# A change to a kernel

A Trainium2 kernel in raw Bass. Each change is traced through the code before it is run; then its result is given, and at the end why.

## The inputs

From the reference program:

~~~python
D_MODEL = 1024
BATCH = 1
SEQ = 256
DEPTH = 2
CHUNK = 64
N_A_LAYERS = DEPTH // 2
N_B_LAYERS = DEPTH - N_A_LAYERS
EPS = 1e-6
MA_HEADS = 8
MA_QK = 64
MA_V = D_MODEL // MA_HEADS
MA_CONV = 4
MA_QK_COLS = 2 * MA_HEADS * MA_QK
MA_PROJ = MA_QK_COLS + 2 * D_MODEL + 2 * MA_HEADS
SB_HEADS = 16
SB_DIM = D_MODEL // SB_HEADS
SB_BLOCK = 128
PEER_HEADS = 8
PEER_NKEYS = 128
PEER_EXPERTS = PEER_NKEYS * PEER_NKEYS
PEER_QDIM = 256
PEER_TOPK = 16
PEER_BLOCK = 128
N_EVEN = (DEPTH + 1) // 2
N_ODD = DEPTH // 2
DIFF_HEADS = 4
DIFF_QK_DIM = 64
DIFF_V_DIM = 2 * DIFF_QK_DIM
ATTN_Q_BLOCK = 128
MOBA_HEADS = 4
MOBA_HEAD_DIM = 128
MOBA_BLOCK = 256
MOBA_TOPK = 3
MOBA_Q_CHUNK = 64
DIFF_QK_W = DIFF_HEADS * 2 * DIFF_QK_DIM
DIFF_V_W = DIFF_HEADS * DIFF_V_DIM
MOBA_W = MOBA_HEADS * MOBA_HEAD_DIM
HY_IN_W = 2 * DIFF_QK_W + DIFF_V_W + 3 * MOBA_W
HY_MIX_W = DIFF_V_W + MOBA_W
GLA_HEADS = 4
GLA_K_W = D_MODEL // 2
GLA_V_W = D_MODEL
GLA_DK = GLA_K_W // GLA_HEADS
LN_EPS = 1e-5
def setup_inputs(seed=0):
    out = dict(first_inputs(seed))
    for name, value in second_inputs(seed + 1).items():
        if name != "x":
            out[name + "_2"] = value
    return out
def setup_inputs(seed=0):
    import zlib
    import numpy as np
    out = dict(_drawn_inputs(seed))
    spreads = {}
    factors = {'ada_b': 3.009,
     'norm_mix_g': 5.918,
     'norm_ffn_g': 4.028,
     'ma_hnorm_g': 7.322,
     'kv_ada_b': 8.0,
     'kv_norm_g': 7.892,
     'k_norm_g': 8.0,
     'sb_q_norm_g': 8.0,
     'diff_lambda_2': 2.998,
     'diff_subln_2': 30.19,
     'gla_b_gate_2': 8.0,
     'gla_norm_2': 26.594}
    for name, (base, spread) in spreads.items():
        noise = np.random.default_rng([zlib.crc32(name.encode()), seed]).standard_normal(out[name].shape)
        drawn = base * np.exp(spread * noise) if base else spread * noise
        out[name] = jnp.asarray(drawn.astype(out[name].dtype))
    for name, factor in factors.items():
        out[name] = (out[name] * factor).astype(out[name].dtype)
    return out
~~~

## The kernel

This version passes the check below. Parts that the changes do not touch are left out, as marked.

~~~python
import math
import numpy as np
import concourse.bass as bass
from concourse import mybir
from concourse.alu_op_type import AluOpType as ALU
from contextlib import ExitStack
D = 1024
T = 256
TB = T // 128
RING = 4
SPLITS = 3
EPS = 1e-6
# ... lines 13 to 22 left out
FIRST = {}
POS, ADA_POS, KINDS, BOUNDS = [], [], [], []
for _name, _pattern, _n in SEGMENTS:
    FIRST[_name] = len(POS)
# ... lines 27 to 30 left out
ADA_ROWS = len(ADA_POS) // 8
SPLIT_TURNS = (0, 1, 2, 4, 5, 6, 7, 8)
NORMS = {"mix0": (0, 0, 1), "ffn0": (1, 3, 4), "kv": (2, 8, 9), "mix1": (3, 6, 7), "ffn1": (4, 11, 12)}
LN_TURNS = {6: 0, 7: 1, 8: 2}
# ... lines 35 to 49 left out
def build(nc, io, out):
# ... lines 51 to 57 left out
    with ctx:
        def sem(name):
            return ctx.enter_context(nc.semaphore(name))
        def sbuf(name, shape, dtype=fp32):
            return ctx.enter_context(nc.sbuf_tensor(name, shape, dtype))
        ring = sbuf("weight_ring", [128, RING, D])
        x = sbuf("x", [128, TB, D])
        ident = sbuf("ident", [128, 128])
        iota = sbuf("iota", [128, 128])
        stat = sbuf("stat", [128, 256])
        wsplit = sbuf("weight_split", [128, SPLITS, 2, D], fp32r)
        hTsplit = sbuf("hT_split", [128, 2, 8, T], fp32r)
        hidden = sbuf("hidden_split", [128, 3, 2, T], fp32r)
        mods = sbuf("mods", [128, ADA_ROWS, 8])
# ... lines 72 to 79 stand in the diff
        tok = arena[:, 3 * D:5 * D].rearrange("p (a n) -> p a n", a=TB)
        COMMON = 5 * D
        normed_low = arena[:, 0:2 * D].rearrange("p (c t) -> p c t", t=T)
        normed_tok = arena[:, 3 * D:5 * D].rearrange("p (c t) -> p c t", t=T)
        HIGH, REST = 0, 1
# ... lines 85 to 107 left out
        after_dve = Chain(dve, "dve_step_done")
# ... lines 109 to 114 left out
        mods_in = sem("mods_in")
# ... lines 116 to 134 left out
        turned = sem("turned")
        turned_out = sem("turned_out")
        high_ready = sem("weight_high_ready")
        split_ready = sem("weight_split_ready")
        x_split_ready = sem("hT_split_ready")
# ... lines 140 to 146 left out
        def passes(out_, stationary, moving, start, stop):
            order = ((HIGH, HIGH), (HIGH, REST), (REST, HIGH))
            for n, (s_part, m_part) in enumerate(order):
                mm = pe.matmul(out_, stationary(s_part), moving(m_part), start=start and n == 0, stop=stop and n == 2,
                               skip_group_check=True)
            return mm
        def refilled(eng, n):
            pos = POS[n - 1] + RING
            eng.wait_ge(tile_full[slot(pos)], full(pos))
        def high(n, i=0, step=1):
            d = stride(POS, n, step, 2) if not isinstance(i, int) else 0
            act.wait_ge(tile_full[slot(POS[n])], i * (16 * d // RING) + full(POS[n]))
            if n >= SPLITS:
                act.wait_ge(tiles_used, i * step + (n - SPLITS + 1))
            act.activation(wsplit[:, n % SPLITS, HIGH, :], ring[:, slot(POS[n]), :], ACT.Copy).then_inc(high_ready, 1)
# ... lines 162 to 164 left out
        def rest(eng, n, i=0, step=1):
            eng.wait_ge(high_ready, i * step + (n + 1))
            w = wsplit[:, n % SPLITS]
            eng.tensor_tensor(w[:, REST, :], ring[:, slot(POS[n]), :], w[:, HIGH, :].bitcast(fp32), ALU.subtract).then_inc(split_ready, 1)
        def rests_pool(n0, count):
            if n0:
                pool.wait_ge(split_ready, n0)
                refilled(pool, n0)
# ... lines 173 to 180 stand in the diff
                    pe.wait_ge(split_ready, n0 + c + 1)
                w = wsplit[:, (n0 + c) % SPLITS]
                for b in range(TB) if tb is None else (tb,):
                    for half in range(2):
                        mm = passes(ps[:, bank + 2 * b + half, :], lambda part: rows_of(part, c)[:, b * 128:(b + 1) * 128],
                                    lambda part: w[:, part, half * 512:(half + 1) * 512], c == 0, c == 7)
# ... lines 187 to 202 left out
        def lin_cols(n, dst, i=0, step=1, turn=None, split=None):
            pe.wait_ge(split_ready, i * step + (n + 1))
# ... lines 205 to 211 left out
        def gate_w(part):
            return hidden[:, 0, part, 0:128].rearrange("p (c g) -> p c g", c=8)
        def gate_w_act(src):
            act.activation(gate_w(HIGH), src, ACT.Copy).then_inc(gate_w_high, 1)
        def gate_w_dve(n, src):
            dve.wait_ge(gate_w_high, n + 1)
            dve.tensor_tensor(gate_w(REST), src, gate_w(HIGH).bitcast(fp32), ALU.subtract).then_inc(gate_w_ready, 1)
# ... lines 219 to 226 stand in the diff
        def turn_pe(n, src):
            for g in range(4):
                tb, cg = divmod(g, 2)
                if cg == 0 and n in X_TURNS:
                    pe.wait_ge(x_ready if tb else x_half, X_TURNS[n])
                elif cg == 0:
                    pe.wait_ge(src_ready, src_count(n) + tb + 1)
                if g == 0 and n >= 1:
# ... lines 235 to 254 stand in the diff
            for g in range(4):
                tb, cg = divmod(g, 2)
                if cg == 0:
                    hold_pe(between if tb else ahead, bank if tb else ahead_bank)
                if cg == 0 and n in X_TURNS:
                    pe.wait_ge(x_ready if tb else x_half, X_TURNS[n])
                elif cg == 0 and n != 3:
                    pe.wait_ge(src_ready, src_count(n) + tb + 1)
                if g == 0 and n >= 1:
                    pe.wait_ge(turned_out, 4 * n)
                for q in range(4):
                    c = 4 * cg + q
# ... lines 267 to 297 stand in the diff
        var = stat[:, 2:4]
        std = stat[:, 4:6]
        rstd = stat[:, 6:8]
        def sqrt_table_act():
            act.activation(stat[:, 8:9], ident[:, 0:1], ACT.Sqrt)
        def rms_act(k, n0=None):
# ... lines 304 to 307 left out
            def root(tb):
                act.wait_ge(rms_var, 2 * k + tb + 1)
                act.activation(std[:, tb:tb + 1], var[:, tb:tb + 1], ACT.Sqrt).then_inc(rms_std, 1)
# ... lines 311 to 330 left out
        def rows_done(k, tb, done_tiles):
            if tb:
                dve.wait_ge(tiles_used, done_tiles)
# ... lines 334 to 340 left out
        def residual_dve(k, gate_k, gate, done_tiles, n0, rms=None, bank=0):
# ... lines 342 to 347 left out
            rows_done(k, 1, done_tiles)
            after_dve(gated_dve(1, gate, bank))
            if rms is not None:
                rms_var_dve(rms, 0)
            add_dve(1)
            if rms is not None:
# ... lines 354 to 368 stand in the diff
            rows_done(4 + k, tb, done_tiles)
            y = ps[:, bank + 2 * tb:bank + 2 * tb + 2, :].rearrange("p a b -> p (a b)")
# ... lines 371 to 377 left out
            after_dve(dve.reciprocal(rstd[:, tb:tb + 1], std[:, tb:tb + 1]))
        def ln_unit_dve(k, tb):
# ... lines 380 to 393 stand in the diff
            dve.wait_ge(rows_in, 16 * 2 * (k + 1))
# ... lines 395 to 424 left out
        def mod_sum_pe(row, acc, bank, i=0):
# ... lines 426 to 431 left out
        def mod_out_dve(row, bank, i=0):
# ... lines 433 to 435 left out
        def scale_dve(norm):
            k, _, scale = NORMS[norm]
# ... lines 438 to 440 left out
        def gate_spread_pe(k, bank):
            row = GATE_ROW[k]
            pe.wait_ge(mod_ready, row + 1)
            for c in range(8):
                mm = pe.matmul(ps[:, bank + c // 4, (c % 4) * 128:(c % 4 + 1) * 128], mods[:, row, c:c + 1].broadcast_to([128, 128]), ident[:],
                               start=True, stop=True)
            mm.then_inc(gate_spread, 1)
        def gate_act(k, bank, dst):
            act.wait_ge(gate_spread, k + 1)
            act.activation(dst, ps[:, bank:bank + 2, :].rearrange("p a b -> p (a b)"), ACT.Copy).then_inc(gate_ready, 1)
# ... lines 451 to 453 left out
        def dense_pe(n0, n, jbefore, turn_n):
# ... lines 455 to 476 left out
            def turn(i, first):
# ... lines 478 to 516 left out
        def dense_dve(n0, n, jbefore, pbefore, factor):
# ... lines 518 to 532 left out
            def step(j, p1, p2, i, wait, ps_=None):
# ... lines 534 to 554 left out
        ml_wg, ml_bif, ml_conv_w = ml(8, 16), ml(2, parts=8), ml(8, 4)
# ... lines 556 to 558 left out
        ml_i, ml_f, ml_lnf, ml_F, ml_u, ml_M, ml_sum, ml_nm = (ml(T, parts=8) for _ in range(8))
# ... lines 560 to 569 left out
        ml_par, ml_gates, ml_fabs, ml_exp, ml_ln, ml_M_r, ml_msum, ml_nm_ready, ml_M_out, ml_M_in = (sem("mlstm_" + s) for s in (
# ... lines 571 to 578 left out
        ML_T = FIRST["mlstm"]
        ML_O = FIRST["mlstm_out"]
        QK_BANK = (4, 5, 0, 1, 2, 3, 4, 5)
        def mlstm_pool():
# ... lines 583 to 585 left out
            for dst, src in ((ml_wg, io["ml_wg"]), (ml_bif, io["ml_bif"]), (ml_conv_w, io["ml_conv_w"]), (ml_mask, io["ml_mask"]),
                             (ml_sel, io["ml_sel"]), (ml_pick, io["ml_pick"]), (ml_hnorm, io["ml_hnorm"])):
                pool.dma_start(dst, src).then_inc(ml_par, 16)
            rests_pool(ML_T, 3)
            pool.wait_ge(ml_M_r, 1)
            pool.dma_start(ml_rows.rearrange("(h t) -> h t", t=T), ml_M).then_inc(ml_M_out, 16)
            for n in range(ML_T + 3, ML_T + 5):
# ... lines 593 to 605 stand in the diff
                for c in range(8):
                    chunk_split(0, c)
                    mm = passes(ps[0:8, 6 + g, 0:T], lambda part: gate_w(part)[:, c, 8 * g:8 * g + 8], lambda part: hTsplit[:, part, c, :],
                                c == 0, c == 7)
            mm.then_inc(ml_gates, 1)
            for c in range(8):
                if c >= 6:
                    pe.wait_ge(ml_conv, c - 5)
                lin_cols(ML_T + c, ps[:, QK_BANK[c], 0:T])
            pe.wait_ge(ml_conv, 6)
            def scores(h):
# ... lines 617 to 688 left out
        def mlstm_act():
# ... lines 690 to 703 left out
            def silu(c):
# ... lines 705 to 708 left out
                else:
                    act.wait_ge(ml_ones_set, 1)
                    for odd in range(2):
                        p = slice(64 * odd, 64 * odd + 64)
                        step = act.activation(ml_keys[p, 2 * (c - 4) + odd, :], y[p], ACT.Silu)
# ... lines 714 to 726 left out
            def decay(h):
# ... lines 728 to 730 left out
                for at, src, lo, tb in ((0, ml_arg, 0, 0), (128, ml_Mb, 128, 0), (T, ml_arg, 128, 1)):
                    step = act.activation(ml_e[:, h % 2, at:at + 128], src[:, h, lo:lo + 128], ACT.Exp, scale=-1.0, bias=ml_cols[:, tb, h:h + 1])
# ... lines 733 to 750 left out
            for h in range(8):
# ... lines 752 to 757 left out
                act.activation(ml_th[:, h % 2], ps[:, 6 + h % 2, 0:T], ACT.Tanh, scale=0.5).then_inc(ml_th_r, 1)
# ... lines 759 to 773 left out
        def mlstm_dve():
# ... lines 775 to 783 left out
            dve.wait_ge(mods_in, 16 * 3)
# ... lines 785 to 787 left out
            norm_turn_dve(0, normed_low)
            dve.wait_ge(ml_par, 16 * 7)
            gate_w_dve(0, ml_wg)
            dve.wait_ge(ml_gates, 1)
            dve.wait_ge(ml_ones_set, 3)
            after_dve(dve.tensor_scalar(ml_i, ps[0:8, 6, 0:T], ml_bif[:, 0:1], None, ALU.add))
            after_dve(dve.tensor_scalar(ml_f, ps[0:8, 7, 0:T], ml_bif[:, 1:2], None, ALU.add))
            dve.scalar_tensor_tensor(out=ml_lnf, in0=ml_f, scalar=-1.0, in1=ml_f, op0=ALU.mult, op1=ALU.max).then_inc(ml_fabs, 1)
            after_dve(dve.tensor_scalar(ml_hnorm, ml_hnorm, 0.5, None, ALU.mult))
            dve.wait_ge(ml_ln, 1)
            after_dve(dve.scalar_tensor_tensor(out=ml_f, in0=ml_f, scalar=0.0, in1=ml_lnf, op0=ALU.min, op1=ALU.subtract))
            after_dve(dve.tensor_tensor_scan(ml_F, ml_one, ml_f, 0.0, ALU.mult, ALU.add))
            after_dve(dve.tensor_tensor(ml_u, ml_i, ml_F, ALU.subtract))
# ... lines 801 to 803 left out
            for c in range(8):
                dve.wait_ge(ml_tap, c + 1)
                y, raw = ml_y[:, c % 2, :], ps[:, QK_BANK[c], 0:T]
                for tap in range(1, 4):
                    last = dve.scalar_tensor_tensor(out=y[:, tap:T], in0=raw[:, 0:T - tap], scalar=ml_conv_w[:, c, 3 - tap:4 - tap],
                                                    in1=y[:, tap:T], op0=ALU.mult, op1=ALU.add)
# ... lines 810 to 819 stand in the diff
                dve.wait_ge(ml_sc, h + 1)
                dve.wait_ge(ml_e_r, h + 1)
# ... lines 822 to 850 left out
            def out_rest(h):
                dve.wait_ge(ml_xh, h + 1)
                dve.tensor_tensor(mlstm_out(REST, h), ml_x[:, h % 2], mlstm_out(HIGH, h).bitcast(fp32), ALU.subtract).then_inc(ml_out, 1)
            def two_out(h):
                out(h)
                out(h + 1)
# ... lines 857 to 862 stand in the diff
            weigh(0)
            rest(dve, ML_T + 16)
            for a in (24, 25):
                ada_dve(a, ml_acc[:, 1])
            rest(dve, ML_T + 17)
# ... lines 868 to 915 left out
        STEP, ACT_J = 4, 2
# ... lines 917 to 1113 left out
        def peer_dve(l, turn):
# ... lines 1115 to 1187 left out
            def places_i(q):
                if q >= 2:
                    dve.wait_ge(pr_built, STEPS * l + q - 1)
                for a in range(STEP):
                    t = STEP * q + a
                    step = dve.tensor_scalar(pr_ohi[:, q % 2, a, :], iota[:], pr_cols[:, 0, t:t + 1], pr_cols[:, 2, t:t + 1], ALU.is_equal, ALU.mult)
# ... lines 1194 to 1255 left out
        sb_gate = sb(D)
# ... lines 1257 to 1262 left out
        def sb_params_pool():
            pool.wait_ge(x_ready, 2)
            for dst, src in ((sb_pairs, io["sb_pairs"]), (sb_mask, io["sb_mask"]), (sb_g, io["sb_gains"])):
                pool.dma_start(dst, src).then_inc(sb_par, 16)
            pool.memset(sb_f, 1.0).then_inc(sb_ones, 1)
        def sb_pe():
# ... lines 1269 to 1274 left out
            def q_sums(c):
# ... lines 1276 to 1278 left out
                for tb in range(TB):
                    at = 16 * tb + 2 * c
                    mm = pe.matmul(ps[:, 2, at:at + 2], sb_sq[:, c % 2, tb * 128:(tb + 1) * 128], sb_head, start=True, stop=True)
                mm.then_inc(sb_sums, 1)
            for c in range(8):
                if c >= 2:
                    pe.wait_ge(sb_raw, c - 1)
                lin_cols(SB_T + c, ps[:, c % 2, 0:T], turn=None if c else 2)
# ... lines 1287 to 1298 stand in the diff
            for c in range(8):
                if c >= 2:
                    pe.wait_ge(sb_q_r, c - 1)
                lin_cols(FIRST["sb_q"] + c, ps[:, c % 2, 0:T], split=None if c else sb_hq)
# ... lines 1303 to 1345 left out
        def sb_act():
# ... lines 1347 to 1355 left out
            def k_std(c):
# ... lines 1357 to 1359 left out
                act.activation(sb_std[:, c % 2], ps[:, 2 + c % 2, 0:T], ACT.Sqrt, bias=sb_gg[:, 1:2]).then_inc(sb_std_r, 1)
            sqrt_table_act()
            act.wait_ge(sb_gg_r, 1)
            for c in range(8):
                act.wait_ge(tiles_used, SB_T + c + 1)
                square(c, c % 2)
                act.activation(sb_kT[:, c, :], ps[:, c % 2, 0:T], ACT.Copy).then_inc(sb_raw, 1)
# ... lines 1367 to 1376 stand in the diff
            for c in range(6):
                more_high()
            act.wait_ge(tiles_used, FIRST["sb_v"] + 8)
            for tb in range(TB):
                rows_ = ps[:, 4 + 2 * tb:6 + 2 * tb, :].rearrange("p a (c h d) -> p (a c) h d", h=2, d=64)
                for odd in range(2):
                    step = act.activation(sb_v[:, tb, :, odd, 64 * odd:64 * odd + 64], rows_[:, :, odd, :], ACT.Copy)
                step.then_inc(sb_v_r, 1)
            for c in range(8):
                act.wait_ge(tiles_used, FIRST["sb_q"] + c + 1)
                square(8 + c, c % 2)
                act.activation(sb_qT[:, c, :], ps[:, c % 2, 0:T], ACT.Copy).then_inc(sb_q_r, 1)
# ... lines 1389 to 1394 left out
            def rests(h):
# ... lines 1396 to 1398 left out
                for tb in range(TB):
                    lo, hi = (0, 128) if tb == 0 else (128, 384)
                    step = act.activation(sb_f[:, h % 2, lo + tb:hi + tb], ps[:, 3 - h % 2, lo:hi], ACT.Sigmoid, scale=sb_rq[:, 1, 16 * tb + h:16 * tb + h + 1])
                step.then_inc(sb_f_r, 1)
            def turned_out_(h):
# ... lines 1404 to 1406 left out
                act.activation(sb_aT[:, h % 2], ps[:, 6 + h % 2, 0:384], ACT.Copy).then_inc(sb_t_r, 1)
# ... lines 1408 to 1420 left out
        def sb_dve():
# ... lines 1422 to 1426 left out
            for c in range(8):
# ... lines 1428 to 1431 left out
                for odd in range(2):
                    p = slice(64 * odd, 64 * odd + 64)
                    step = dve.scalar_tensor_tensor(out=sb_keys[p, 2 * c + odd, :], in0=sb_kT[p, c, :], scalar=sb_gg[p, 0:1], in1=r[p], op0=ALU.mult, op1=ALU.mult)
# ... lines 1435 to 1443 left out
            for odd in range(2):
                step = dve.memset(sb_v[:, :, :, odd, 64 - 64 * odd:128 - 64 * odd].rearrange("p a c d -> p (a c) d"), 0.0)
# ... lines 1446 to 1485 left out
        HY_T = FIRST["hy"]
# ... lines 1487 to 1617 left out
        SPREAD_AT = ((2, 0), (2, T), (3, 0), (2, 0))
        def hy_act():
# ... lines 1620 to 1629 left out
            def soft(u):
                kind, h, n = UNITS[u]
                scale = 64 ** -0.5 if kind == "d" else 128 ** -0.5
# ... lines 1633 to 1662 left out
            def root(j, n):
                act.wait_ge(ml_var_r, 2 + j + n)
                act.activation(hy_stat[:, 1, 2 * j:2 * j + 2 * n], hy_stat[:, 0, 2 * j:2 * j + 2 * n], ACT.Sqrt).then_inc(ml_std_r, 1)
# ... lines 1666 to 1670 left out
            for tb in range(TB):
                act.activation(hy_v[:, tb], ps[:, 2 * tb:2 * tb + 2, :].rearrange("p a b -> p (a b)"), ACT.Copy).then_inc(hy_vr, 1)
# ... lines 1673 to 1693 left out
            high(HY_O + 5)
            root(3, 1)
            scaled_high(2)
            outs(7)
# ... lines 1698 to 1704 stand in the diff
            after_dve(dve.memset(hy_dk, 0.0))
            dve.wait_ge(hy_par, 16 * 5)
# ... lines 1707 to 1713 left out
            def rotated(u):
# ... lines 1715 to 1717 left out
                first = dve.tensor_tensor(hy_t[:, 0], hy_x[:, u % 2], cos, ALU.mult)
# ... lines 1719 to 1732 left out
            def maxima(u):
                kind, h, n = UNITS[u]
                scale = 64 ** -0.5 if kind == "d" else 128 ** -0.5
# ... lines 1736 to 1768 left out
            def variance(j):
                bank, at = ((7, 0), (7, 0), (3, 384), (1, 0))[j]
# ... lines 1771 to 1775 left out
            def scaled(j):
                bank, at = SPREAD_AT[j]
# ... lines 1778 to 1819 left out
            unscaled_rest(7)
# ... lines 1821 to 1827 stand in the diff
            else:
                pool.wait_ge(x_ready, 4)
            for r, name in enumerate(("ln_mix_g", "ln_mix_b") if k % 2 == 0 else ("ln_ffn_g", "ln_ffn_b")):
                pool.dma_start(dst[:, r, :], io[name][k // 2, :].partition_broadcast(128)).then_inc(rows_in, 16)
        def mlp_pe(n, turn):
# ... lines 1833 to 1850 stand in the diff
        gl_low = gl(T, parts=16)
# ... lines 1852 to 1857 stand in the diff
        gl_p = gl(2, 4, 128)
        gl_sq = gl(4, 2 * T)
        gl_stat = gl(3, 8)
        (gl_par, gl_one_set, gl_low_d, gl_low_r, gl_gd, gl_abs, gl_ln, gl_cols, gl_vr, gl_dec, gl_zeroed, gl_e, gl_qk_r, gl_att, gl_masked, gl_off, gl_p_r,
# ... lines 1862 to 1865 left out
        GL_T = FIRST["gla"]
# ... lines 1867 to 1873 left out
        def gla_zero_pool():
            for lvl in range(GLA_LEVELS):
                for n, dst in enumerate((gl_qd, gl_kd)[:2 if lvl < GLA_LEVELS - 1 else 1]):
                    pool.wait_ge(tiles_used, FIRST["mlp0"] + 6 + 6 * lvl + 3 * n)
                    pool.memset(dst[:, lvl], 0.0).then_inc(gl_zeroed, 1)
        def gla_pool():
            pool.memset(gl_one, 1.0).then_inc(gl_one_set, 1)
            for dst, src in ((gl_wl, io["gla_low"]), (gl_wu, io["gla_up"]), (gl_bg, io["gla_bg"]), (gl_mask, io["gla_mask"]),
                             (gl_norm, io["gla_norm"])):
                pool.dma_start(dst, src).then_inc(gl_par, 16)
        def gla_pe():
            norm_turn_pe(7, x)
            pe.wait_ge(gl_par, 16 * 5)
            pe.wait_ge(gate_w_ready, 2)
            for c in range(8):
                chunk_split(7, c)
                mm = passes(ps[0:16, 6, 0:T], lambda part: gate_w(part)[:, c, :], lambda part: hTsplit[:, part, c, :], c == 0, c == 7)
            mm.then_inc(gl_low_d, 1)
            def gates(c):
                if c == 0:
                    pe.wait_ge(gl_low_r, 1)
                    for h in range(4):
                        mm = pe.matmul(ps[:, 6 + h // 2, T * (h % 2):T * (h % 2) + T], gl_wu[:, h * 128:(h + 1) * 128], gl_low, start=True, stop=True)
                        if h % 2:
                            mm.then_inc(gl_gd, 1)
            lin_rows(GL_T, 0, between=gates)
# ... lines 1900 to 1909 left out
            def scores(h):
# ... lines 1911 to 1919 left out
                for n in range(GLA_LEVELS):
# ... lines 1921 to 1923 left out
                    for b in range(2):
                        at = 256 * (n % 2) + 128 * b
# ... lines 1926 to 1938 left out
            def sums(h):
# ... lines 1940 to 1944 left out
                for tb in range(TB):
                    for a in range(2):
                        at = T * a + 128 * tb
                        mm = pe.matmul(ps[:, 4, T + 2 * h + tb:T + 2 * h + tb + 1], gl_sq[:, h, at:at + 128], ones_col, start=a == 0, stop=a == 1)
                mm.then_inc(ml_ss, 1)
            def spread(h):
                pe.wait_ge(gl_rs_r, max(h, 1))
                bank, at = (7, T * h) if h < 2 else (5 + h % 2, 0)
# ... lines 1953 to 1975 left out
            def beside_out(c):
# ... lines 1977 to 1982 left out
                    sums(3)
# ... lines 1984 to 1993 stand in the diff
            highs_act(GL_T + 3, 1)
            act.wait_ge(gl_abs, 1)
            after_act(act.activation(gl_l, gl_l, ACT.Exp, scale=-1.0))
            act.activation(gl_l, gl_l, ACT.Ln, bias=1.0).then_inc(gl_ln, 1)
            highs_act(GL_T + 4, 4)
            def decay(lvl):
# ... lines 2000 to 2004 left out
                act.activation(second, second, ACT.Exp, scale=1.0 / 16).then_inc(gl_e, 1)
            def col_out(c):
                act.wait_ge(tiles_used, GL_C + c + 1)
                if c < 4:
                    dst, scale = gl_r[:, c], 1.0
                elif c % 2 == 0:
                    dst, scale = gl_q[:, (c - 4) // 2], 128 ** -0.5
                else:
                    dst, scale = gl_k[:, (c - 4) // 2], 1.0
                act.activation(dst, ps[:, 4 + c % 2, 0:T], ACT.Copy, scale=scale).then_inc(gl_cols, 1)
# ... lines 2015 to 2019 left out
            act.wait_ge(tiles_used, GL_T + 8)
            for tb in range(TB):
                act.activation(gl_v[:, tb], ps[:, 2 * tb:2 * tb + 2, :].rearrange("p a b -> p (a b)"), ACT.Copy).then_inc(gl_vr, 1)
# ... lines 2023 to 2040 left out
            def root(h, n):
                act.wait_ge(ml_var_r, 6 + max(h, 1))
                act.activation(gl_stat[:, 1, 2 * h:2 * h + 2 * n], gl_stat[:, 0, 2 * h:2 * h + 2 * n], ACT.Sqrt).then_inc(ml_std_r, 1)
            def out_high(h):
                act.wait_ge(ml_x_r, 12 + h + 1)
                for c in (2 * h, 2 * h + 1):
                    if c == 3:
                        act.wait_ge(tiles_used, GL_O)
                    act.activation(mlstm_out(HIGH, c), gl_r[:, c], ACT.Copy).then_inc(ml_xh, 1)
# ... lines 2050 to 2066 left out
            high(GL_O + 4)
            root(2, 1)
            out_high(2)
            high(GL_O + 5)
            root(3, 1)
# ... lines 2072 to 2082 stand in the diff
            g, l = gla_flat(gl_g), gla_flat(gl_l)
            for h in range(4):
# ... lines 2085 to 2095 left out
            def differences(lvl):
# ... lines 2097 to 2103 left out
                dve.tensor_tensor(gla_halves(lvl, gl_qd[:, lvl])[1], b2, edge, ALU.subtract).then_inc(gl_dec, 1)
            def decayed(pair, lvl):
                at = slice(2 * T * pair, 2 * T * pair + 2 * T)
# ... lines 2107 to 2166 left out
            def out(h):
                bank, at = (7, T * h) if h < 2 else (5 + h % 2, 0)
# ... lines 2169 to 2174 left out
            def out_rest(h):
                for c in (2 * h, 2 * h + 1):
                    dve.wait_ge(ml_xh, 16 + c + 1)
                    dve.tensor_tensor(mlstm_out(REST, c), gl_r[:, c], mlstm_out(HIGH, c).bitcast(fp32), ALU.subtract).then_inc(ml_out, 1)
# ... lines 2179 to 2205 left out
            variance(3, 1)
            rstd(3, 1)
# ... lines 2208 to 2214 stand in the diff
            eng.dma_start(x[:], io["x"]).then_inc(x_in, 16)
            eng.dma_start(c_col, io["c"]).then_inc(c_in, 16)
            for s in range(RING):
                eng.dma_start(ring[:, s, :], io["stream"][s]).then_inc(tile_full[s], 16)
            def refill(pos, i, s_step, a_step, step):
                if KINDS[pos] == "s":
                    eng.wait_ge(split_ready, i * s_step + (POS.index(pos) + 1))
                else:
                    eng.wait_ge(ada_used, i * a_step + (ADA_POS.index(pos) + 1))
                src = io["stream"][pos + RING] if isinstance(i, int) else \
                    io["stream"][bass.ds(i * step + (pos + RING), 1), :, :].rearrange("a p n -> p (a n)")
                eng.dma_start(ring[:, slot(pos), :], src).then_inc(tile_full[slot(pos)], 16)
# ... lines 2227 to 2241 left out
        def _(eng):
            eng.memset(ones_col, 1.0).then_inc(ones_set, 1)
            eng.dma_start(ident[:], io["ident"]).then_inc(consts_in, 16)
            eng.dma_start(iota[:], io["iota"]).then_inc(consts_in, 16)
            eng.dma_start(mods[:], io["mods"]).then_inc(mods_in, 16)
# ... lines 2247 to 2393 left out
def kernel(**inputs):
# ... lines 2395 to 2398 left out
    io = {k: nc.dram_tensor("in_" + k, v.shape, mybir.dt.float32, kind="ExternalInput").ap() for k, v in arrays.items()}
# ... lines 2400 to 2403 left out
~~~

## The check

Each version is built for the chip and then run in the instruction-level simulator with its race detector on. The run must end, and the outputs must be finite and agree with the reference within bounds. A version can fail by a data race, a semaphore race, a deadlock, NaN or inf, wrong values, a read of memory that it has not written, or a refusal by the build. The simulator fills memory that was never written with NaN and refuses most reads of bytes that still belong to an earlier tile.

## Change 1, to the kernel above

~~~diff
--- before.py
+++ after.py
@@ -72,8 +72,7 @@
         gains = sbuf("gains", [128, len(NORMS), 8])
         ln_cols = sbuf("ln_columns", [128, 2 * len(LN_TURNS), 8])
         ROUTE, EDGE = T * 128, T * 128 + 768 + D
-        arena_r = sbuf("arena", [128, EDGE], fp32r)
-        arena = arena_r[:].bitcast(fp32)
+        arena = sbuf("arena", [128, EDGE])
         ps = ctx.enter_context(nc.psum_tensor("ps", [128, 8, 512], fp32))
         edge_a, edge_b = arena[:, ROUTE:ROUTE + 768], arena[:, ROUTE + 768:EDGE]
         rows = arena[:, 0:3 * D].rearrange("p (r n) -> p r n", r=3)
@@ -173,8 +172,8 @@
             for n in range(n0, n0 + count):
                 rest(pool, n)
         def chunk_split(turn, c):
-            if turn is not None and c % 4 == 0:
-                pe.wait_ge(x_split_ready, 4 * SPLIT_TURNS.index(turn) + 3 + c // 4)
+            if turn is not None and c in (0, 4, 6):
+                pe.wait_ge(x_split_ready, 4 * SPLIT_TURNS.index(turn) + {0: 2, 4: 3, 6: 4}[c])
         def lin_rows(n0, bank, turn=None, tail=False, split=None, split0=0, between=None, rows_of=lambda part, c: hTsplit[:, part, c, :]):
             def tile(c, tb):
                 if tb in (None, 0):
@@ -219,8 +218,8 @@
         X_TURNS = {5: 4, 6: 5, 7: 6, 8: 7}
         def src_count(n):
             return 2 * (n - sum(m < n for m in (3, *X_TURNS)))
-        HOLDS = {0: (0, 2, 0, 30, 2), 1: (28, 2, 0, 28, 2), 2: (28, 5, 0, 28, 0), 4: (28, 5, 0, 28, 0), 6: (28, 1, 10, 28, 1),
-                 7: (28, 7, 10, 28, 0), 8: (28, 6, 10, 28, 0)}
+        HOLDS = {1: (28, 2, 4, 14, 2), 2: (28, 5, 4, 14, 0), 4: (28, 5, 4, 14, 0), 6: (0, 1, 26, 14, 1),
+                 7: (0, 7, 26, 14, 0), 8: (0, 6, 26, 14, 0)}
         def hold_pe(times, bank):
             for _ in range(times):
                 pe.transpose(ps[:, bank, 0:128], ident[:], ident[:])
@@ -235,20 +234,32 @@
                     pe.wait_ge(turned_out, 4 * n)
                 for q in range(4):
                     c = 4 * cg + q
-                    mm = pe.transpose(ps[:, 4 + g, q * 128:(q + 1) * 128], src[:, tb, c * 128:(c + 1) * 128], ident[:])
+                    mm = pe.transpose(ps[:, (4, 6, 5, 7)[g], q * 128:(q + 1) * 128], src[:, tb, c * 128:(c + 1) * 128], ident[:])
                 mm.then_inc(turned, 1)
-        def turn_act(n, dst=hTsplit[:, HIGH]):
-            for g in range(4):
-                tb, cg = divmod(g, 2)
-                act.wait_ge(turned, 4 * n + g + 1)
-                act.activation(dst[:, 4 * cg:4 * cg + 4, tb * 128:(tb + 1) * 128],
-                               ps[:, 4 + g, :].rearrange("p (q t) -> p q t", q=4), ACT.Copy).then_inc(turned_out, 1)
+        def turned_half(tb):
+            return ps[:, 4 + 2 * tb, :].rearrange("p (q t) -> p q t", q=4)
+        def half_of(v, tb):
+            return v[:, 0:4, tb * 128:(tb + 1) * 128]
+        def pair_of(v, m):
+            return v[:, 4 + 2 * m:6 + 2 * m, :]
+        def by_blocks(v):
+            return v.rearrange("p c (b t) -> p c b t", b=2)
+        def turn_act(n):
+            high = hTsplit[:, HIGH]
+            for tb in range(TB):
+                act.wait_ge(turned, 4 * n + 2 * tb + 1)
+                act.activation(half_of(high, tb), ps[:, 4 + tb, :].rearrange("p (q t) -> p q t", q=4), ACT.Copy).then_inc(turned_out, 1)
+            act.wait_ge(turned, 4 * n + 4)
+            for m in range(2):
+                act.activation(by_blocks(pair_of(high, m)), ps[:, 6:8, 256 * m:256 * m + 256].rearrange("p b (c t) -> p c b t", c=2), ACT.Copy).then_inc(turned_out, 1)
         def turn_rest_dve(n):
-            for g in range(4):
-                tb, cg = divmod(g, 2)
-                part = lambda k: hTsplit[:, k, 4 * cg:4 * cg + 4, tb * 128:(tb + 1) * 128]
-                dve.wait_ge(turned_out, 4 * n + g + 1)
-                dve.tensor_tensor(part(REST), ps[:, 4 + g, :].rearrange("p (q t) -> p q t", q=4), part(HIGH).bitcast(fp32),
+            high, low = (hTsplit[:, k] for k in (HIGH, REST))
+            for tb in range(TB):
+                dve.wait_ge(turned_out, 4 * n + tb + 1)
+                dve.tensor_tensor(half_of(low, tb), ps[:, 4 + tb, :].rearrange("p (q t) -> p q t", q=4), half_of(high, tb).bitcast(fp32), ALU.subtract).then_inc(x_split_ready, 1)
+            for m in range(2):
+                dve.wait_ge(turned_out, 4 * n + 3 + m)
+                dve.tensor_tensor(by_blocks(pair_of(low, m)), ps[:, 6:8, 256 * m:256 * m + 256].rearrange("p b (c t) -> p c b t", c=2), by_blocks(pair_of(high, m)).bitcast(fp32),
                                   ALU.subtract).then_inc(x_split_ready, 1)
         def norm_turn_pe(n, src=tok):
             ahead, ahead_bank, between, behind, bank = HOLDS.get(n, (0,) * 5)
@@ -267,31 +278,48 @@
                     mm = pe.transpose(ps[:, 4 + g, q * 128:(q + 1) * 128], src[:, tb, c * 128:(c + 1) * 128], ident[:])
                 mm.then_inc(turned, 1)
             hold_pe(behind, bank)
-        def norm_turn_act(n, scale, bias, normed):
-            for g in range(4):
-                tb, cg = divmod(g, 2)
-                act.wait_ge(turned, 4 * n + g + 1)
-                for q in range(4):
-                    c = 4 * cg + q
-                    step = act.activation(normed[:, c, tb * 128:(tb + 1) * 128], ps[:, 4 + g, q * 128:(q + 1) * 128], ACT.Identity,
-                                          scale=scale[:, c:c + 1], bias=bias[:, c:c + 1])
-                step.then_inc(turned_out, 1)
+        def half_out_act(n, tb, scale, bias, normed):
+            act.wait_ge(turned, 4 * n + 2 * tb + 1)
+            for c in range(4):
+                step = act.activation(normed[:, c, tb * 128:(tb + 1) * 128], turned_half(tb)[:, c], ACT.Identity, scale=scale[:, c:c + 1], bias=bias[:, c:c + 1])
+            step.then_inc(turned_out, 1)
+        def pairs_out_act(n, scale, bias, normed):
+            act.wait_ge(turned, 4 * n + 4)
+            for c in range(4, 8):
+                step = act.activation(normed[:, c].rearrange("p (b t) -> p b t", b=2), ps[:, 5:8:2, 128 * (c - 4):128 * (c - 4) + 128], ACT.Identity,
+                                      scale=scale[:, c:c + 1], bias=bias[:, c:c + 1])
+                if c % 2:
+                    step.then_inc(turned_out, 1)
         def modulated_turn_act(n, norm, scaled, normed=normed_low):
             k, shift, _ = NORMS[norm]
             act.wait_ge(scale_ready, scaled)
-            norm_turn_act(n, gains[:, k], mods[:, shift], normed)
-        def ln_turn_act(n, normed):
-            k = LN_TURNS[n]
-            act.wait_ge(mods_in, 16 * 3)
-            norm_turn_act(n, ln_cols[:, 2 * k], ln_cols[:, 2 * k + 1], normed)
+            for tb in range(TB):
+                half_out_act(n, tb, gains[:, k], mods[:, shift], normed)
+            pairs_out_act(n, gains[:, k], mods[:, shift], normed)
+        def half_high_dve(n, tb, normed):
+            dve.wait_ge(turned_out, 4 * n + tb + 1)
+            after_dve(dve.tensor_copy(half_of(hTsplit[:, HIGH], tb), half_of(normed, tb)))
+        def half_rest_dve(n, tb, normed):
+            high, low = (half_of(hTsplit[:, k], tb) for k in (HIGH, REST))
+            dve.tensor_tensor(low, half_of(normed, tb), high.bitcast(fp32), ALU.subtract).then_inc(x_split_ready, 1)
+        def pairs_split_dve(n, normed):
+            for m in range(2):
+                high, low = (pair_of(hTsplit[:, k], m) for k in (HIGH, REST))
+                dve.wait_ge(turned_out, 4 * n + 3 + m)
+                after_dve(dve.tensor_copy(high, pair_of(normed, m)))
+                dve.tensor_tensor(low, pair_of(normed, m), high.bitcast(fp32), ALU.subtract).then_inc(x_split_ready, 1)
         def norm_turn_dve(n, normed):
-            for g in range(4):
-                tb, cg = divmod(g, 2)
-                part = lambda k: hTsplit[:, k, 4 * cg:4 * cg + 4, tb * 128:(tb + 1) * 128]
-                src = normed[:, 4 * cg:4 * cg + 4, tb * 128:(tb + 1) * 128]
-                dve.wait_ge(turned_out, 4 * n + g + 1)
-                after_dve(dve.tensor_copy(part(HIGH), src))
-                dve.tensor_tensor(part(REST), src, part(HIGH).bitcast(fp32), ALU.subtract).then_inc(x_split_ready, 1)
+            for tb in range(TB):
+                half_high_dve(n, tb, normed)
+                half_rest_dve(n, tb, normed)
+            pairs_split_dve(n, normed)
+        def ln_turn_dve(n, normed, n0):
+            half_rest_dve(n, 0, normed)
+            refilled(dve, n0)
+            rest(dve, n0)
+            half_high_dve(n, 1, normed)
+            half_rest_dve(n, 1, normed)
+            pairs_split_dve(n, normed)
         def turned_all(n):
             pe.wait_ge(turned_out, 4 * n + 4)
         ss = stat[:, 0:2]
@@ -354,15 +382,28 @@
                 rms_tok_dve(rms, 0)
                 rms_var_dve(rms, 1)
                 rms_tok_dve(rms, 1)
-        def ln_act(k, n0=None):
-            sqrt_table_act()
-            for tb in range(TB):
-                if n0 is not None:
-                    high(n0 + tb)
+        def ln_act(k, n0=None, turn=None, normed=None, beside=None):
+            def root(tb):
                 act.wait_ge(ln_var, 2 * k + tb + 1)
                 act.activation(std[:, tb:tb + 1], var[:, tb:tb + 1], ACT.Sqrt).then_inc(ln_std, 1)
-            if n0 is not None:
-                high(n0 + 2)
+            sqrt_table_act()
+            if turn is None:
+                for tb in range(TB):
+                    root(tb)
+                return
+            r = LN_TURNS[turn]
+            columns = ln_cols[:, 2 * r], ln_cols[:, 2 * r + 1]
+            high(n0)
+            root(0)
+            high(n0 + 1)
+            act.wait_ge(mods_in, 16 * 3)
+            half_out_act(turn, 0, *columns, normed)
+            high(n0 + 2)
+            root(1)
+            if beside is not None:
+                beside()
+            half_out_act(turn, 1, *columns, normed)
+            pairs_out_act(turn, *columns, normed)
         bn = stat[:, 16:40].rearrange("p (a b c) -> p a b c", a=2, b=2)
         agg = stat[:, 40:44].rearrange("p (a b) -> p a b", a=2)
         def ln_sum_dve(k, tb, done_tiles, bank=0):
@@ -380,14 +421,13 @@
             ln_rstd_dve(k, tb)
             dve.tensor_scalar(x[:, tb], x[:, tb], agg[:, tb, 0:1], rstd[:, tb:tb + 1], ALU.subtract,
                               ALU.mult).then_inc(x_ready if tb else x_half, 1)
-        def layer_norm_dve(k, done_tiles, n0, bank=0):
+        def layer_norm_dve(k, done_tiles, turn, normed, bank=0):
             ln_sum_dve(k, 0, done_tiles, bank)
             ln_var_dve(k, 0)
-            refilled(dve, n0)
-            rest(dve, n0)
+            ln_unit_dve(k, 0)
             ln_sum_dve(k, 1, done_tiles, bank)
-            ln_unit_dve(k, 0)
             ln_var_dve(k, 1)
+            half_high_dve(turn, 0, normed)
             ln_unit_dve(k, 1)
         def affine_dve(k, turn):
             dve.wait_ge(turned, 4 * turn + 4)
@@ -593,13 +633,14 @@
                 rest(pool, n)
             pool.wait_ge(ml_M_out, 16)
             pool.dma_start(ml_Mb.rearrange("p h t -> p (h t)"), ml_rows.partition_broadcast(128)).then_inc(ml_M_in, 16)
-            for n in range(ML_T + 5, ML_T + 8):
+            for n in range(ML_T + 5, ML_T + 10):
                 rest(pool, n)
         def mlstm_pe():
             pe.wait_ge(ones_set, 1)
             mod_sum_pe(0, ml_acc[:, 0], 0)
+            norm_turn_pe(0)
             mod_sum_pe(1, ml_acc[:, 1], 1)
-            norm_turn_pe(0)
+            hold_pe(24, 2)
             pe.wait_ge(ml_par, 16 * 7)
             pe.wait_ge(gate_w_ready, 1)
             for g in range(2):
@@ -810,10 +851,7 @@
                     if tap < 3:
                         after_dve(last)
                 last.then_inc(ml_conv, 1)
-            refilled(dve, ML_T + 8)
-            rest(dve, ML_T + 8)
             ada_dve(16, ml_acc[:, 0])
-            rest(dve, ML_T + 9)
             dve.wait_ge(ml_M_in, 16)
             dve.tensor_tensor(ml_arg, ml_Mb, ml_mask.unsqueeze(1).broadcast_to([128, 8, T]), ALU.add).then_inc(ml_arg_r, 1)
             def weigh(h):
@@ -857,6 +895,7 @@
                 out_rest(h)
                 out_rest(h + 1)
             ada_dve(17, ml_acc[:, 0])
+            refilled(dve, ML_T + 10)
             for c in range(2, 8):
                 rest(dve, ML_T + 8 + c)
                 ada_dve(16 + c, ml_acc[:, 0])
@@ -1287,12 +1326,13 @@
                 if c == 0:
                     norm_turn_pe(3)
                 elif c == 1:
-                    turned_all(3)
-                    gate_spread_pe(2, 4)
                     pe.wait_ge(sb_par, 16 * 3)
                     k_sums(0)
                 else:
                     k_sums(c - 1)
+                if c == 4:
+                    turned_all(3)
+                    gate_spread_pe(2, 4)
             pe.wait_ge(gate_ready, 3)
             lin_rows(FIRST["sb_v"], 4, between=lambda c: k_sums(7) if c == 0 else None)
             pe.wait_ge(sb_raw, 8)
@@ -1367,10 +1407,10 @@
                 more_high()
                 if c == 0:
                     modulated_turn_act(3, "mix1", 4, sb_normed)
-                if c == 1:
-                    gate_act(2, 4, sb_gate)
                 if c:
                     k_std(c - 1)
+                if c == 5:
+                    gate_act(2, 4, sb_gate)
             more_high()
             more_high()
             k_std(7)
@@ -1698,7 +1738,7 @@
             high(HY_O + 6)
             scaled_high(3)
             high(HY_O + 7)
-            ln_act(0, FIRST["mlp0"])
+            ln_act(0, FIRST["mlp0"], 6, normed_tok)
         def hy_dve():
             turn_rest_dve(5)
             rests_dve(HY_T)
@@ -1821,7 +1861,7 @@
             rstd(3, 1)
             scaled(3)
             out_rest(6, hy_o[:, 3])
-            layer_norm_dve(0, HY_T + 32, FIRST["mlp0"], bank=4)
+            layer_norm_dve(0, HY_T + 32, 6, normed_tok, bank=4)
         def ln_pool(k, dst):
             if k:
                 pool.wait_ge(x_affine, k)
@@ -1833,18 +1873,20 @@
             norm_turn_pe(turn, x)
             dense_pe(FIRST[f"mlp{n}"], 32, 256 + 32 * n, turn)
         def mlp_act(n, turn):
-            ln_turn_act(turn, normed_tok)
             dense_act(FIRST[f"mlp{n}"], 32, 256 + 32 * n, ACT.Relu)
-            ln_act(2 * n + 1, None if n else GL_T)
+            if n:
+                ln_act(3)
+            else:
+                ln_act(1, GL_T, 7, gl_normed, gla_gate_act)
         def mlp_dve(n, turn):
-            norm_turn_dve(turn, normed_tok)
+            ln_turn_dve(turn, normed_tok, FIRST[f"mlp{n}"])
             rests_dve(FIRST[f"mlp{n}"])
             affine_dve(2 * n, turn)
             dense_dve(FIRST[f"mlp{n}"], 32, 256 + 32 * n, 32 * n, lambda j, i: activated[:, j % 3, :])
             if n:
                 last_norm_dve(3, FIRST["mlp1"] + 64)
             else:
-                layer_norm_dve(1, FIRST["mlp0"] + 64, GL_T)
+                layer_norm_dve(1, FIRST["mlp0"] + 64, 7, gl_normed)
         gl = Place(2 * D, EDGE)
         gl_wl, gl_wu, gl_bg = gl(8, 16), gl(512, parts=16), gl(4)
         gl_mask, gl_norm = gl(GLA_LEVELS, 128), gl(2)
@@ -1852,6 +1894,7 @@
         gl_q, gl_k, gl_b, gl_one = gl(4, T), gl(4, T), gl(4, T), gl(T)
         gl_qd, gl_kd = gl(GLA_LEVELS, 4 * T), gl(GLA_LEVELS - 1, 4 * T)
         gl_v = gl(TB, D)
+        gl_normed = gl_v.rearrange("p a n -> p (a n)").rearrange("p (c t) -> p c t", t=T)
         gl_r = gl(8, T)
         gl_g, gl_l = gl(4, T), gl(4, T)
         gl_m = gl(GLA_LEVELS * T)
@@ -1984,10 +2027,10 @@
                 elif c == 3:
                     spread(3)
             lin_rows(GL_O, 0, None, True, split=ml_out, split0=16, between=beside_out, rows_of=mlstm_out)
-        def gla_act():
+        def gla_gate_act():
             act.wait_ge(gl_par, 16 * 5)
             gate_w_act(gl_wl)
-            ln_turn_act(7, gl_v.rearrange("p a n -> p (a n)").rearrange("p (c t) -> p c t", t=T))
+        def gla_act():
             act.wait_ge(gl_low_d, 1)
             act.activation(gl_low, ps[0:16, 6, 0:T], ACT.Copy).then_inc(gl_low_r, 1)
             act.activation(stat[:, 9:10], ident[:, 0:1], ACT.Exp)
@@ -2072,11 +2115,11 @@
             high(GL_O + 6)
             out_high(3)
             high(GL_O + 7)
-            ln_act(2, FIRST["mlp1"])
+            ln_act(2, FIRST["mlp1"], 8, normed_tok)
         def gla_dve():
             dve.wait_ge(gl_par, 16 * 5)
             gate_w_dve(1, gl_wl)
-            norm_turn_dve(7, gl_v.rearrange("p a n -> p (a n)").rearrange("p (c t) -> p c t", t=T))
+            ln_turn_dve(7, gl_normed, GL_T)
             rests_dve(GL_T)
             rest(dve, GL_T + 3)
             dve.wait_ge(gl_one_set, 1)
@@ -2208,7 +2251,7 @@
             out(3)
             out_rest(3)
             affine_dve(1, 7)
-            layer_norm_dve(2, GL_T + 32, FIRST["mlp1"])
+            layer_norm_dve(2, GL_T + 32, 8, normed_tok)
         block = ctx.enter_context(nc.Block())
         @block.sync
         def _(eng):
~~~

### Trace

1. The hunks in order.
 - `arena` is declared fp32; `arena_r` goes.
 - `chunk_split` waits at c 0, 4, 6.
 - `HOLDS` counts and banks.
 - `turn_pe`/`turn_act`/`turn_rest_dve`: banks 4-7, `turned`, `turned_out`, `x_split_ready`.
 - `norm_turn_act`/`norm_turn_dve` are cut into halves (chunks 0-3 per token block) and pairs (chunks 4-7, both blocks); `ln_turn_dve` is new.
 - `ln_act` takes over the LN turn; `layer_norm_dve` is reordered.
 - mlstm: Pool takes rests 8 and 9; PE swaps `norm_turn_pe(0)` with `mod_sum_pe(1)`; DVE `refilled` moves to 10.
 - sb: `gate_spread_pe` and `gate_act` move later.
 - `mlp_*`, `gla_*` callers; `gl_normed` and `gla_gate_act` are new names.

2. Arena. Every printed use slices it (`arena[:, 3 * D:5 * D]`), which a tensor handle allows, and yields fp32 as before. Uses of `arena_r` in left-out lines cannot be checked; no printed line names it.

3. Norm turn banks. `norm_turn_pe` writes bank 4+g, with g = 2*tb+cg. Block 0 chunks 0-3 land in bank 4 (count 4n+1), and block 1 chunks 0-3 in bank 6 (4n+3). `turned_half(tb)` is bank 4+2*tb and waits for 4n+2*tb+1, giving 1 and 3: a match. Chunks 4-7 sit in banks 5 and 7; `ps[:, 5:8:2, ...]` selects exactly those after 4n+4. For c=6 the columns are 256:384, matching q=2. The output `normed[:, c]` splits as (b t) with b=2, so [128,2,128] on both sides. PE writes bank 5 or 6 while ACT reads bank 4, so those banks are disjoint.

4. Plain turn banks. `(4, 6, 5, 7)[g]` puts block 0 in 4 (low) and 6 (high), block 1 in 5 and 7. `turn_act` reads 4+tb after 4n+2*tb+1, then 6:8 after 4n+4. For m=1, columns 256:512 are q=2,3, which are chunks 6,7; `pair_of(v,1)` is 6:8. Both sides permute to p c b t. Values are right.

5. Do ACT and DVE share a bank here? After `turned_out` reaches 4n+3, DVE's m=0 subtraction reads banks 6 and 7, columns 0:256, while ACT's m=1 copy may still read columns 256:512 of the same banks. No wait separates them. The old form used a bank per g. The Trainium skill's PSUM page says that on silicon even two reads of one bank × quadrant collide. For the check, the bytes are disjoint and both sides only read; nothing printed shows that the simulator reports a read beside a read. This stays open as a risk.

6. Counters. `turned_out` per turn: 2 halves plus c=5 and c=7, which is 4. `x_split_ready` per turn: halves 2, pairs 2, which is 4. `chunk_split` base 4*index: c=0 waits 2 (both blocks of chunks 0-3), c=4 waits 3 (chunks 4,5), c=6 waits 4. For turn 8, index 7: 30, 31, 32. These hold. For `turned_out`, count 2 covers chunks 0-3 and count 4 covers all; turn 3's splitter is left out.

7. Layer norm order, turn 6, `bank=4`. DVE: sum(0), var(0), unit(0) raises `x_half`, then sum(1) reads banks 6,7. PE after `x_half` transposes block 0 into banks 4,5, already read by sum(0), then holds write bank 1. Banks 6,7 are written only after `x_ready`, which follows sum(1). Turns 7 and 8 use bank 0: their outputs are 0-3, block 1 is in 2,3, and holds write bank 0. Could a hold hit bank 2 while sum(1) reads? `between` uses `bank`, 0 there, so no.

8. Turns 1, 2 and 4 gain `between=4` in bank 2, 0, 0. These follow block 0's `src_ready`. In `residual_dve`, `gated_dve(1)` is inside `after_dve` before the `rms_tok_dve(rms, 0)` call. The PSUM reads on that path are therefore finished.

9. Cycle test for LN. ACT: high(n0), root(0), high(n0+1), `half_out_act(0)`, high(n0+2), root(1), beside, half 1, pairs. DVE: unit(0) needs root(0); `half_high_dve(turn, 0)` needs `turned_out` 4n+1, which needs PE after `x_half`; unit(1) needs root(1), which needs var(1), issued before `half_high_dve`. On PE, the highs wait only for earlier tiles: high(n0+2) needs `tiles_used` n0, all older PE work. No cycle.

10. Early writes by ACT into `normed_tok`/`gl_normed`. They follow `turned` 4n+1, raised by PE after all earlier matmuls, so older PE readers are done. DVE's sum(1) can now run beside them; its printed operands are PSUM, with statistics in `stat`. `hTsplit` HIGH, written by `half_high_dve`, has the same PE guard. `half_rest_dve(n, 0)` follows a completed copy through `after_dve`.

11. `gla_gate_act` overwrites `hidden[:, 0]`, read by mlp0 matmuls. It comes after root(1), whose `ln_var` follows `rows_done` with all of mlp0's tiles. `gl_par` comes from Pool, and `gla_pool`'s printed lines wait on nothing. The gate closes there. `gl_normed` has the shape [128, 8, 256] from `gl(TB, D)`, defined before `mlp_act` is called.

12. Splits. Pool does 5..9, in order on one queue. DVE does `refilled(dve, ML_T + 10)`, which waits on the ring refill that itself waited for `split_ready` of tile 9, so tile 10's increment follows. `ln_turn_dve` keeps `refilled` before `rest(dve, n0)`, with `rests_dve` after. No wait can be met by the wrong increment.

13. PE start. `norm_turn_pe(0)` now precedes `mod_sum_pe(1)`. Would DVE need row 1 before it raises `src_ready`? The DVE lines around the `mods_in` wait are left out; transposes need only tokens, while scale reaches ACT later. PE then runs row 1, so `scale_ready` is not behind ACT. `hold_pe(24, 2)` uses bank 2, already a hold bank there.

14. sb. PE spreads gate 2 into banks 4,5 at c=4, after `turned_all(3)`; k sums use 2 and 3, columns 0 and 1. ACT copies at c=5, after `tiles_used` for tile 5, which PE issues later than the spread. `sb_gate` readers still wait for `gate_ready` 3.

15. Weighing: counts, banks and hand-offs close. The riskiest new access is ACT's `half_out_act(turn, 0)` beside DVE's sum(1), closed by the `turned` wait and separate banks. The paired reads of banks 6 and 7 and the left-out DVE start lines remain the doubts. The forecast is that the version passes; failing that, a bank conflict would come first.

Verdict before the run: it passes the check (chance of passing: 73 in 100).

### Result

The version failed with a data race.

~~~text
PsumBankConflict: PSUM bank conflict (core 0): DVE READ(ps) and the earlier Activation READ(ps) both use PSUM bank 6, partitions 0-31, and nothing orders them: the earlier instruction is Activation instruction #2118 and engine DVE is only synchronized with Activation instructions through #2117.
Prior Instruction I-23140 : ACT Activation out=[dt.float32r@hT_split_set+1536:[[4096, 128], [1, 512]]] in=[dt.float32@ps_set+3328:[[4096, 128], [128, 2], [512, 2], [1, 128]], 0, 1, 0] func=ActivationFunctionType.Copy  update:S[turned_out]++1
Current Instruction I-29328 : DVE TensorTensor wait:S[turned_out]>=23 out=[dt.float32r@hT_split_set+3072:[[4096, 128], [1, 512]]] in=[dt.float32@ps_set+3072:[[4096, 128], [128, 2], [512, 2], [1, 128]], dt.float32@hT_split_set+1024:[[4096, 128], [1, 512]]] op=AluOpType.subtract  update:S[hT_split_ready]++1
~~~

## Trying a fix

Step 5 found this pair. I-29328 is the m=0 subtraction of `turn_rest_dve(5)`, released at `turned_out` 23; its `ps` offset is 3072. I-23140 is ACT's m=1 copy, offset 3328, whose own increment makes 24. The repair makes m=0 wait for `4 * n + 4`.

~~~diff
--- before.py
+++ after.py
@@ -259,5 +259,5 @@
                 dve.tensor_tensor(half_of(low, tb), ps[:, 4 + tb, :].rearrange("p (q t) -> p q t", q=4), half_of(high, tb).bitcast(fp32), ALU.subtract).then_inc(x_split_ready, 1)
             for m in range(2):
-                dve.wait_ge(turned_out, 4 * n + 3 + m)
+                dve.wait_ge(turned_out, 4 * n + 4)
                 dve.tensor_tensor(by_blocks(pair_of(low, m)), ps[:, 6:8, 256 * m:256 * m + 256].rearrange("p b (c t) -> p c b t", c=2), by_blocks(pair_of(high, m)).bitcast(fp32),
                                   ALU.subtract).then_inc(x_split_ready, 1)
~~~

At `4 * n + 4` both paired ACT copies have finished with banks 6 and 7, so both DVE subtractions follow them. The earlier DVE reads use banks 4 and 5, which ACT has left by then. `pairs_split_dve` has the same staggered wait but reads only SBUF, so it stays. ACT never waits for DVE within `turn_act`, and the counts do not change. The remaining risk is a second conflict in left-out lines, such as another engine's use of these banks after the turn. Chance of passing: 82 in 100.

The patched version passed the check.

The run confirms that the missing order on banks 6 and 7 was the fault: with `4 * n + 4` the version passes, though it was not run on a chip. The patch cures it and keeps the regrouping. It gives up the overlap of DVE's m = 0 subtraction with ACT's m = 1 copy, which was the conflict itself. The staggered wait `4 * n + 3 + m` in `pairs_split_dve` needs no mending, as DVE reads SBUF there.

## Why change 1 failed

The rule that decides the case goes by bank and quadrant, not by byte: two engines may not read one bank × quadrant at once, even in disjoint columns. It comes from the Trainium skill's PSUM page, and the message applies it.

Before the change, group g had its own bank `4 + g`, and DVE waited for `4 * n + g + 1`, so ACT had finished with a bank before DVE read it.

A chip would be harmed whenever the reads overlap: that page measured ScalarE read with VectorE read raising `PSUM_COLLISION`, mostly with wrong data. This kernel on a chip: not run.

The trace in hindsight. Step 5 reached the pair, the banks, the columns and the missing wait, then left it with "nothing printed shows that the simulator reports a read beside a read". Step 15 carried it forward only as a doubt and ranked "ACT's `half_out_act(turn, 0)` beside DVE's sum(1)" as the riskiest access, though that one closes.

The assumption was that two reads of disjoint bytes are harmless to the check. The skill page that step 5 itself cited counts them as a collision, and step 5 had already found that no wait separates them. Step 15's "counts, banks and hand-offs close" is therefore false; the patched version had to supply the missing hand-off.

Step 4 ends with "Values are right", which holds for the indexing alone and says nothing about who reads the banks at once. The counts of step 6 stand.

To carry over. When a change regroups PSUM reads so that one step spans several banks, list for each wait value which banks ACT and DVE may be reading together. Treat a shared bank × quadrant as a conflict even if both only read disjoint columns.
